# A change to a kernel

A Trainium2 kernel in Tile for eight cores. Each change is traced through the code before it is run; then its result is given, and at the end why.

## The inputs

From the reference program:

~~~python
D_MODEL = 1024
BATCH = 1
SEQ = 1024
DEPTH = 1
D_A = 1024
N_HEADS = 4
HEAD_DIM = D_A // N_HEADS
QK_CONV = 4
CHUNK = 64
D_B = 1024
DW_K = 31
EPS = 1e-6
SPLIT_SIZES = (D_A, D_A, D_A, D_A, N_HEADS, N_HEADS, D_A,
               2 * D_B, D_B,
               D_MODEL, D_MODEL)
N_PROJ = int(sum(SPLIT_SIZES))
SPLIT_POINTS = tuple(int(s) for s in np.cumsum(SPLIT_SIZES)[:-1])
kernel_name = "hybrid_mlstm_conformer_conv_gated_merge"
_first_inputs = setup_float32
_narrow_inputs = setup_float32
_drawn_inputs = setup_float32
def setup_float32(seed: int = 0) -> dict:
    key = jax.random.key(0)
    ks = jax.random.split(key, 16)
    L = DEPTH
    nrm = lambda k, shape, scale: jax.random.normal(k, shape, jnp.float32) * scale
    f_bias = jnp.tile(jnp.linspace(3.0, 6.0, N_HEADS, dtype=jnp.float32), (L, 1))
    b_if = jnp.concatenate([nrm(ks[3], (L, N_HEADS), 0.1),
                            f_bias + nrm(ks[4], (L, N_HEADS), 0.1)], axis=-1)
    return {
        "x": nrm(ks[0], (BATCH, SEQ, D_MODEL), 1.0),
        "norm_g": 1.0 + nrm(ks[1], (L, D_MODEL), 0.02),
        "w_in": nrm(ks[2], (L, D_MODEL, N_PROJ), D_MODEL ** -0.5),
        "b_if": b_if,
        "conv_qk_w": nrm(ks[5], (L, QK_CONV, 2 * D_A), QK_CONV ** -0.5),
        "conv_qk_b": nrm(ks[6], (L, 2 * D_A), 0.02),
        "mhn_g": 1.0 + nrm(ks[7], (L, D_A), 0.02),
        "dw_w": nrm(ks[8], (L, DW_K, D_B), DW_K ** -0.5),
        "dw_b": nrm(ks[9], (L, D_B), 0.02),
        "ln_g": 1.0 + nrm(ks[10], (L, D_B), 0.02),
        "ln_b": nrm(ks[11], (L, D_B), 0.02),
        "w_pa": nrm(ks[12], (L, D_A, D_MODEL), D_A ** -0.5),
        "w_pb": nrm(ks[13], (L, D_B, D_MODEL), D_B ** -0.5),
        "w_out": nrm(ks[14], (L, D_MODEL, D_MODEL), D_MODEL ** -0.5),
        "final_g": 1.0 + nrm(ks[15], (D_MODEL,), 0.02),
    }
def setup_float32(seed=0):
    import zlib
    import numpy as np
    out = dict(_first_inputs(seed))
    spreads = {}
    factors = {'norm_g': 5.851,
     'conv_qk_b': 200.0,
     'mhn_g': 140.405,
     'dw_b': 7.698,
     'ln_g': 133.176,
     'ln_b': 126.552,
     'final_g': 23.367}
    for name, (base, spread) in spreads.items():
        noise = np.random.default_rng([zlib.crc32(name.encode()), seed]).standard_normal(out[name].shape)
        drawn = base * np.exp(spread * noise) if base else spread * noise
        out[name] = __import__('jax').numpy.asarray(drawn.astype(out[name].dtype))
    for name, factor in factors.items():
        out[name] = (out[name] * factor).astype(out[name].dtype)
    return out
def setup_float32(seed=0):
    out = dict(_narrow_inputs(seed))
    wider = {'mhn_g': 4.65, 'ln_g': 4.65, 'ln_b': 4.67, 'final_g': 3.21}
    for name, times in wider.items():
        mean = out[name].mean()
        out[name] = (mean + times * (out[name] - mean)).astype(out[name].dtype)
    return out
def setup_float32(seed=0):
    import zlib
    import numpy as np
    out = dict(_drawn_inputs(seed))
    spreads = {}
    factors = {}
    for name, (base, spread) in spreads.items():
        noise = np.random.default_rng([zlib.crc32(name.encode()), seed]).standard_normal(out[name].shape)
        drawn = base * np.exp(spread * noise) if base else spread * noise
        out[name] = __import__('jax').numpy.asarray(drawn.astype(out[name].dtype))
    for name, factor in factors.items():
        out[name] = (out[name] * factor).astype(out[name].dtype)
    return out
def setup_inputs():
    return {k: jnp.asarray(v).astype(jnp.bfloat16) for k, v in setup_float32(0).items()}
~~~

## The kernel

This version passes the check below.

~~~python
import math
import concourse.bass as bass
from concourse import mybir
from concourse.libnrt import CoreAddress, get_dma_mask_from_physical, logical_to_physical_core_id
from concourse.masks import make_identity
from concourse.kernels.custom_comms.mesh import tile_mesh_allgather_device
BF = mybir.dt.bfloat16
F32 = mybir.dt.float32
ACT = mybir.ActivationFunctionType
OP = mybir.AluOpType
ENG = mybir.EngineType
RG = [list(range(8))]
D = 1024
EPS = 1e-6
PADU = 32
OFF = dict(q=0, k=1024, v=2048, o=3072, i=4096, f=4100, za=4104, a=5128, b=6152, zb=7176, ga=8200, gb=9224)
def input_shard_spec():
    return {}
def route(arm, rank):
    dst = arm.logical - arm.logical % 8 + rank
    src_phys = logical_to_physical_core_id(arm.logical, arm.node_id_4)
    dst_phys = logical_to_physical_core_id(dst, arm.node_id_4)
    peer = CoreAddress.from_physical(dst_phys)
    return peer.pnc, peer.rid, get_dma_mask_from_physical(src_phys, dst_phys)
def kernel(tc, ins, outs):
    nc = tc.nc
    pid = nc.sync.partition_id()
    gpid = nc.gpsimd.partition_id()
    head = gpid // 2
    x = ins["x"][0]
    w_in = ins["w_in"][0].rearrange("(k p) n -> p k n", p=128)
    out = outs[0][0]
    def col(off, n=128):
        return bass.ds(pid * 128 + off, n)
    def gcol(off, n=128):
        return bass.ds(gpid * 128 + off, n)
    with (
        tc.sbuf_pool(name="cst", bufs=1) as cst,
        tc.sbuf_pool(name="wk", bufs=1) as wk,
        tc.sbuf_pool(name="rot", bufs=2) as rot,
        tc.sbuf_pool(name="bigp", bufs=4) as bigp,
        tc.sbuf_pool(name="wp", bufs=8) as wp,
        tc.sbuf_pool(name="f4p", bufs=4) as f4p,
        tc.sbuf_pool(name="t2p", bufs=6) as t2p,
        tc.psum_pool(name="ps", bufs=8) as psp,
        tc.tile_pool(name="drp", bufs=1, space=bass.MemoryType.DRAM) as drp,
        tc.manual_schedule(),
    ):
        def psum(shape=(128, 512), dt=F32):
            return psp.tile(list(shape), dt, name="ps", tag="ps")
        def big(name):
            return bigp.tile([128, 8, D], BF, name=name, tag="big")
        def f4k(name, shape=(128, D)):
            return f4p.tile(list(shape), F32, name=name, tag="f4k")
        def t2(name, shape=(128, D)):
            return t2p.tile(list(shape), BF, name=name, tag="t2")
        ident_f = cst.tile([128, 128], F32, name="ident_f")
        make_identity(nc, ident_f[:])
        ident = cst.tile([128, 128], BF, name="ident")
        nc.vector.tensor_copy(out=ident[:], in_=ident_f[:])
        epst = cst.tile([128, 1], F32, name="epst")
        nc.gpsimd.memset(epst[:], EPS)
        rows8 = lambda t: t[0].rearrange("(k p) -> k p", p=128)
        vrow = wk.tile([8, 128], BF, name="vrow")
        xall = big("xall")
        xt = [xall[:, i, :] for i in range(8)]
        hT = wk.tile([128, 8, D], BF, name="hT")
        W = {}
        def loadx(i):
            nc.sync.dma_start(out=xt[i], in_=x[i * 128 : (i + 1) * 128, :])
        def loadw(n):
            W[n] = wp.tile([128, 8, 128], BF, name=f"w_{n}", tag="w")
            nc.sync.dma_start(out=W[n][:], in_=w_in[:, :, col(OFF[n])])
        def loadbig(n, src):
            t = big(n)
            nc.sync.dma_start(out=t[:], in_=src)
            return t
        nc.scalar.dma_start(out=vrow[:], in_=rows8(ins["norm_g"]))
        loadx(0)
        loadx(1)
        wv = wk.tile([128, 8, 130], BF, name="wv")
        nc.gpsimd.dma_start(out=wv[:, :, 128:129], in_=w_in[:, :, bass.ds(head + OFF["i"], 1)])
        nc.gpsimd.dma_start(out=wv[:, :, 129:130], in_=w_in[:, :, bass.ds(head + OFF["f"], 1)])
        nc.sync.dma_start(out=wv[:, :, 0:128], in_=w_in[:, :, col(OFF["v"])])
        loadx(2)
        loadx(3)
        loadw("q")
        loadx(4)
        loadx(5)
        loadw("k")
        loadx(6)
        loadx(7)
        for n in ("b", "a", "zb", "o", "za"):
            loadw(n)
        km = "(k p) n -> p k n"
        w_ga = loadbig("w_ga", w_in[:, :, OFF["ga"] : OFF["ga"] + D])
        w_gb = loadbig("w_gb", w_in[:, :, OFF["gb"] : OFF["gb"] + D])
        w_pb = loadbig("w_pb", ins["w_pb"][0].rearrange(km, p=128))
        bif_b = wk.tile([128, 2], BF, name="bif_b")
        nc.gpsimd.dma_start(out=bif_b[:, 0:1], in_=ins["b_if"][:, bass.ds(head, 1)].partition_broadcast(128))
        nc.gpsimd.dma_start(out=bif_b[:, 1:2], in_=ins["b_if"][:, bass.ds(head + 4, 1)].partition_broadcast(128))
        vrow2 = wk.tile([32, 128], BF, name="vrow2")
        nc.gpsimd.dma_start(out=vrow2[2:3, :], in_=ins["conv_qk_b"][:, gcol(0)])
        nc.gpsimd.dma_start(out=vrow2[3:4, :], in_=ins["conv_qk_b"][:, gcol(1024)])
        nc.gpsimd.dma_start(out=vrow2[4:8, :], in_=ins["conv_qk_w"][0][:, gcol(0)])
        nc.gpsimd.dma_start(out=vrow2[8:12, :], in_=ins["conv_qk_w"][0][:, gcol(1024)])
        nc.gpsimd.dma_start(out=vrow2[0:1, :], in_=ins["mhn_g"][:, gcol(0)])
        nc.gpsimd.dma_start(out=vrow2[1:2, :], in_=ins["dw_b"][:, gcol(0)])
        nc.gpsimd.dma_start(out=vrow2[12:20, :], in_=rows8(ins["ln_g"]))
        nc.gpsimd.dma_start(out=vrow2[20:28, :], in_=rows8(ins["ln_b"]))
        dwr = wk.tile([128, 128], BF, name="dwr")
        nc.gpsimd.memset(dwr[:], 0.0)
        for i in range(4):
            m0 = 1 if i == 3 else 0
            t0 = 2 - i + 4 * m0
            nc.gpsimd.dma_start(
                out=dwr[32 * i + m0 : 32 * i + 8, :], in_=ins["dw_w"][0][t0 : 31 - i : 4, gcol(0)]
            )
        v1 = wk.tile([128, 8, 129], BF, name="v1")
        nc.gpsimd.memset(v1[:, :, 128:129], 1.0)
        pre = {}
        for n in ("q", "k"):
            pre[n] = t2(f"pre_{n}", (128, 4 + D))
            nc.gpsimd.memset(pre[n][:, 0:4], 0.0)
        ones_f = cst.tile([128, 128], F32, name="ones_f")
        nc.gpsimd.memset(ones_f[:], 1.0)
        tri = cst.tile([128, 128], F32, name="tri")
        nc.gpsimd.affine_select(out=tri[:], in_=ones_f[:], compare_op=OP.is_ge, fill=0.0, base=0, pattern=[[1, 128]], channel_multiplier=-1)
        orow = wk.tile([1, 9], F32, name="orow")
        nc.gpsimd.memset(orow[:], 0.0)
        nsel = cst.tile([8, 8, 128], F32, name="nsel")
        nc.gpsimd.memset(nsel[:], -1.0)
        nc.gpsimd.affine_select(out=nsel[:], in_=nsel[:], compare_op=OP.is_equal, fill=0.0, base=0, pattern=[[-1, 8], [0, 128]], channel_multiplier=1)
        mask = cst.tile([128, 128], F32, name="mask")
        nc.gpsimd.memset(mask[:], 0.0)
        nc.gpsimd.affine_select(out=mask[:], in_=mask[:], compare_op=OP.is_ge, fill=-1e30, base=0, pattern=[[1, 128]], channel_multiplier=-1)
        onesd = cst.tile([128, 128], BF, name="onesd")
        nc.gpsimd.memset(onesd[:], 1.0 / D)
        nhalf = cst.tile([128, 8], F32, name="nhalf")
        nc.gpsimd.memset(nhalf[:], -0.5)
        U4 = wk.tile([128, 4, PADU + D], BF, name="U4")
        nc.gpsimd.memset(U4[:, :, 0 : PADU + 4], 0.0)
        xown = wk.tile([128, D], BF, name="xown")
        nc.gpsimd.dma_start(out=xown[:], in_=x[bass.ds(gpid * 128, 128), :])
        fg = wk.tile([128, D], BF, name="fg")
        nc.gpsimd.dma_start(out=fg[:], in_=ins["final_g"].rearrange("(o n) -> o n", o=1).partition_broadcast(128))
        def rsqrt(o, a, scale, eps, n=1):
            nc.gpsimd.tensor_scalar(out=o, in0=a, scalar1=scale, scalar2=eps, op0=OP.mult, op1=OP.add)
            nc.gpsimd.tensor_tensor(out=o, in0=o, in1=nhalf[:, 0:n], op=OP.pow)
        ss = wk.tile([128, 8], F32, name="ss")
        rstd = wk.tile([128, 8], F32, name="rstd")
        ifT = wk.tile([128, 2, 8], F32, name="ifT")
        xns = {}
        g8 = cst.tile([128, 8], F32, name="g8")
        def norm(i):
            junk = rot.tile([128, D], BF, name="junk")
            c = slice(i, i + 1)
            nc.scalar.activation(out=junk[:], in_=xt[i], func=ACT.Square, accum_out=ss[:, c])
            nc.scalar.activation(out=rstd[:, c], in_=ss[:, c], func=ACT.Sqrt, scale=1.0 / D, bias=epst[:])
            nc.vector.reciprocal(out=rstd[:, c], in_=rstd[:, c])
            xns[i] = rot.tile([128, D], BF, name="xn")
            nc.vector.tensor_scalar(out=xns[i][:], in0=xt[i], scalar1=rstd[:, c], scalar2=None, op0=OP.mult)
        def flip(i):
            pt = psum((128, 8, 128), BF)
            for k in range(8):
                nc.tensor.transpose(pt[:, k, :], xns[i][:, k * 128 : (k + 1) * 128], ident[:])
            nc.vector.tensor_tensor(out=hT[:, :, i * 128 : (i + 1) * 128], in0=pt[:], in1=g8[:].unsqueeze(2).to_broadcast([128, 8, 128]), op=OP.mult)
        def vproj(i):
            p = psum((128, 130))
            for k in range(8):
                nc.tensor.matmul(p[:], lhsT=hT[:, k, i * 128 : (i + 1) * 128], rhs=wv[:, k, :], start=(k == 0), stop=(k == 7))
            nc.scalar.activation(out=v1[:, i, 0:128], in_=p[:, 0:128], func=ACT.Copy)
            nc.vector.tensor_copy(out=ifT[:, :, i], in_=p[:, 128:130])
        def proj(n, h, p=None, k0=0, k1=8):
            if p is None:
                p = psum()
            for k in range(k0, k1):
                nc.tensor.matmul(p[:], lhsT=W[n][:, k, :], rhs=hT[:, k, h * 512 : (h + 1) * 512], start=(k == 0), stop=(k == 7))
            return p
        acc = {n: f4k(f"acc_{n}") for n in ("q", "k")}
        vec = cst.tile([128, 28], F32, name="vec")
        qk = wk.tile([128, 2, D], BF, name="qk")
        qkr = wk.tile([128, 2, D], BF, name="qkr")
        QK = ("q", "k")
        def wc(j, t):
            return vec[:, 4 + 4 * j + t : 5 + 4 * j + t]
        def conv_in(n, h):
            j = QK.index(n)
            c = slice(h * 512, (h + 1) * 512)
            p = proj(n, h)
            nc.scalar.activation(out=pre[n][:, 4 + h * 512 : 4 + (h + 1) * 512], in_=p[:], func=ACT.Copy)
            nc.scalar.activation(out=acc[n][:, c], in_=p[:], func=ACT.Identity, scale=wc(j, 3), bias=vec[:, 2 + j : 3 + j])
        def conv_tap(n, h, t):
            j = QK.index(n)
            c = slice(h * 512, (h + 1) * 512)
            nc.vector.scalar_tensor_tensor(out=acc[n][:, c], in0=pre[n][:, 1 + t + h * 512 : 1 + t + (h + 1) * 512], scalar=wc(j, t), in1=acc[n][:, c], op0=OP.mult, op1=OP.add)
        gps = psum((128, 8), BF)
        nc.tensor.transpose(gps[:], vrow[:], ident[0:8, 0:8])
        nc.vector.tensor_copy(out=g8[:], in_=gps[:])
        norm(0)
        norm(1)
        flip(0)
        norm(2)
        flip(1)
        vproj(0)
        norm(3)
        flip(2)
        vproj(1)
        norm(4)
        flip(3)
        vproj(2)
        norm(5)
        flip(4)
        vproj(3)
        vps = psum((128, 28), BF)
        nc.tensor.transpose(vps[:], vrow2[0:28, :], ident[0:28, 0:28])
        nc.vector.tensor_copy(out=vec[:], in_=vps[:])
        norm(6)
        flip(5)
        vproj(4)
        norm(7)
        flip(6)
        conv_in("q", 0)
        flip(7)
        vproj(5)
        conv_in("k", 0)
        vproj(6)
        vproj(7)
        hTown = wk.tile([128, 8, 128], BF, name="hTown")
        nc.sync.dma_start(out=hTown[:], in_=hT[:, :, bass.ds(pid * 128, 128)])
        w_pa = loadbig("w_pa", ins["w_pa"][0].rearrange(km, p=128))
        bif = wk.tile([128, 2], F32, name="bif")
        gi = wk.tile([128, 8], F32, name="gi")
        gf = wk.tile([128, 8], F32, name="gf")
        gt = wk.tile([128, 8], F32, name="gt")
        lf = wk.tile([128, 8], F32, name="lf")
        cs = wk.tile([128, 8], F32, name="cs")
        nc.vector.tensor_copy(out=bif[:], in_=bif_b[:])
        nc.vector.tensor_scalar(out=gf[:], in0=ifT[:, 1, :], scalar1=bif[:, 1:2], scalar2=None, op0=OP.add)
        nc.vector.scalar_tensor_tensor(out=gt[:], in0=gf[:], scalar=-1.0, in1=gf[:], op0=OP.mult, op1=OP.max)
        nc.scalar.activation(out=gt[:], in_=gt[:], func=ACT.Exp, scale=-1.0)
        nc.scalar.activation(out=gt[:], in_=gt[:], func=ACT.Ln, bias=1.0)
        nc.vector.tensor_scalar(out=gi[:], in0=ifT[:, 0, :], scalar1=bif[:, 0:1], scalar2=None, op0=OP.add)
        for t in (2, 1, 0):
            conv_tap("q", 0, t)
        conv_in("q", 1)
        nc.vector.scalar_tensor_tensor(out=lf[:], in0=gf[:], scalar=0.0, in1=gt[:], op0=OP.min, op1=OP.subtract)
        nc.vector.tensor_tensor_scan(out=cs[:], data0=ones_f[:, 0:8], data1=lf[:], initial=0.0, op0=OP.mult, op1=OP.add)
        nc.vector.tensor_tensor(out=cs[:], in0=cs[:], in1=lf[:], op=OP.subtract)
        conv_in("k", 1)
        fps = psum((128, 8))
        nc.tensor.matmul(fps[:], lhsT=tri[:], rhs=lf[:], start=True, stop=False)
        nc.tensor.matmul(fps[:], lhsT=ones_f[:], rhs=cs[:], start=False, stop=True)
        for t in (2, 1, 0):
            conv_tap("q", 1, t)
        nc.scalar.activation(out=qk[:, 0, :], in_=acc["q"][:], func=ACT.Silu)
        Fc = wk.tile([128, 8], F32, name="Fc")
        nc.vector.tensor_copy(out=Fc[:], in_=fps[:])
        av = wk.tile([128, 8], F32, name="av")
        nc.vector.tensor_tensor(out=av[:], in0=gi[:], in1=Fc[:], op=OP.subtract)
        abias = wk.tile([128, 8], F32, name="abias")
        nc.vector.tensor_scalar(out=abias[:], in0=av[:], scalar1=-math.log(16.0), scalar2=None, op0=OP.add)
        u = t2("u")
        def unit_b(h):
            pb = proj("b", h)
            sb = rot.tile([128, 512], BF, name="sb", tag="half", bufs=3)
            nc.scalar.activation(out=sb[:], in_=pb[:], func=ACT.Tanh, scale=0.5)
            return sb
        def unit_u(h, sb, pa):
            nc.vector.scalar_tensor_tensor(out=u[:, h * 512 : (h + 1) * 512], in0=sb[:], scalar=1.0, in1=pa[:], op0=OP.add, op1=OP.mult)
        sb0 = unit_b(0)
        aps = psum((8, 128))
        nc.tensor.transpose(aps[:], av[:], ident_f[:])
        aT = wk.tile([8, 128], F32, name="aT")
        nc.vector.tensor_copy(out=aT[:], in_=aps[:])
        Mr = wk.tile([8, 128], F32, name="Mr")
        nc.vector.tensor_tensor_scan(out=Mr[:], data0=aT[:], data1=aT[:], initial=0.0, op0=OP.max, op1=OP.max)
        conv_tap("k", 0, 2)
        conv_tap("k", 0, 1)
        pa0 = proj("a", 0, None, 0, 4)
        tps = psum((1, 8))
        nc.tensor.transpose(tps[:], Mr[:, 127:128], ident_f[0:8, 0:8])
        trow = wk.tile([1, 8], F32, name="trow")
        nc.vector.tensor_copy(out=trow[:], in_=tps[:])
        nc.vector.tensor_tensor_scan(out=orow[:, 1:9], data0=trow[:], data1=trow[:], initial=0.0, op0=OP.max, op1=OP.max)
        conv_tap("k", 0, 0)
        conv_tap("k", 1, 2)
        proj("a", 0, pa0, 4, 8)
        ops_ = psum((8, 1))
        nc.tensor.transpose(ops_[:], orow[:, 0:8], ident_f[0:1, 0:1])
        ocol = wk.tile([8, 1], F32, name="ocol")
        nc.vector.tensor_copy(out=ocol[:], in_=ops_[:])
        Mx = wk.tile([8, 128], F32, name="Mx")
        nc.vector.tensor_scalar(out=Mx[:], in0=Mr[:], scalar1=ocol[:], scalar2=None, op0=OP.max)
        conv_tap("k", 1, 1)
        conv_tap("k", 1, 0)
        nc.scalar.activation(out=qk[:, 1, :], in_=acc["k"][:], func=ACT.Silu)
        with tc.collective(replica_groups=RG, shared_outs=[qkr[:]], sems=1, stream="pair") as cc:
            (recv,) = cc.sems
            for arm in tc.SwitchCoreId([ENG.Pool], n=128):
                pnc, rid, m = route(arm, (arm.logical % 8) ^ 1)
                cc.remote_dma(qkr[:], qk[:], remote_sem=recv, pid=pnc, routing_id=rid, dma_engine_mask=m)
                cc.wait_inc(recv, bin(m).count("1"), acquire=[qkr[:]])
        unit_u(0, sb0, pa0)
        ud = drp.tile([128, D], BF, name="ud")
        nc.sync.dma_start(out=ud[:, 0:512], in_=u[:, 0:512])
        sb1 = unit_b(1)
        mps = psum((128, 8))
        nc.tensor.transpose(mps[:], Mx[:], ident_f[0:8, 0:8])
        flo = wk.tile([128, 8], F32, name="flo")
        nc.vector.tensor_tensor(out=flo[:], in0=mps[:], in1=Fc[:], op=OP.add)
        negM = f4k("negM", (128, 8, 128))
        for h in range(2):
            p = psum()
            for b in range(4):
                nc.tensor.matmul(p[:, b * 128 : (b + 1) * 128], lhsT=nsel[:, 4 * h + b, :], rhs=Mx[:], start=True, stop=True)
            nc.vector.tensor_copy(out=negM[:, 4 * h : 4 * h + 4, :], in_=p[:].rearrange("p (b t) -> p b t", b=4))
        pa1 = proj("a", 1)
        unit_u(1, sb1, pa1)
        nc.sync.dma_start(out=ud[:, 512:], in_=u[:, 512:])
        for i in range(4):
            nc.sync.dma_start(out=U4[32 * i : 32 * i + 32, :, PADU + i :], in_=ud[:].rearrange("(j c) t -> c j t", j=4)[:, :, 0 : D - i])
        negMd = f4k("negMd", (128, 8, 128))
        nc.vector.tensor_tensor(out=negMd[:], in0=negM[:], in1=mask[:].unsqueeze(1).to_broadcast([128, 8, 128]), op=OP.add)
        nc.scalar.activation(out=flo[:], in_=flo[:], func=ACT.Exp, scale=-1.0)
        dec = [wk.tile([128, (8 - s) * 128], BF, name=f"dec{s}") for s in range(8)]
        for s in range(7):
            nc.scalar.activation(out=dec[s][:, 128:], in_=negM[:, s + 1 :, :].rearrange("p b t -> p (b t)"), func=ACT.Exp, bias=abias[:, s : s + 1])
        for s in range(8):
            nc.scalar.activation(out=dec[s][:, 0:128], in_=negMd[:, s, :], func=ACT.Exp, bias=abias[:, s : s + 1])
        A1 = wk.tile([128, 8, 256], BF, name="A1")
        for h in range(2):
            p = proj("zb", h)
            nc.scalar.activation(out=A1[:, 4 * h : 4 * h + 4, 128:256], in_=p[:].rearrange("p (b t) -> p b t", b=4), func=ACT.Silu)
        def scores(s, lo, hi):
            p = psum((128, hi - lo))
            nc.tensor.matmul(p[:], lhsT=qk[:, 1, s * 128 : (s + 1) * 128], rhs=qk[:, 0, lo:hi], start=True, stop=False)
            nc.tensor.matmul(p[:], lhsT=qkr[:, 1, s * 128 : (s + 1) * 128], rhs=qkr[:, 0, lo:hi], start=False, stop=True)
            o = s * 128
            nc.vector.tensor_tensor(out=dec[s][:, lo - o : hi - o], in0=p[:], in1=dec[s][:, lo - o : hi - o], op=OP.mult)
        A2 = wk.tile([128, 8, 130], BF, name="A2")
        ssq = wk.tile([128, 8], F32, name="ssq")
        nums = {}
        def values(b0, n):
            p = psum((128, n, 129))
            for b in range(b0, b0 + n):
                for s in range(b + 1):
                    nc.tensor.matmul(p[:, b - b0, :], lhsT=dec[s][:, (b - s) * 128 : (b - s + 1) * 128], rhs=v1[:, s, :], start=(s == 0), stop=(s == b))
            d = p[:, :, 128]
            den = rot.tile([128, 3], F32, name="den")
            nc.vector.tensor_tensor(out=den[:, 0:n], in0=d, in1=flo[:, b0 : b0 + n], op=OP.max)
            nc.vector.scalar_tensor_tensor(out=den[:, 0:n], in0=d, scalar=-1.0, in1=den[:, 0:n], op0=OP.mult, op1=OP.max)
            nc.vector.reciprocal(out=den[:, 0:n], in_=den[:, 0:n])
            hh = rot.tile([128, 3, 128], BF, name="hh")
            nc.vector.tensor_tensor(out=hh[:, 0:n, :], in0=p[:, :, 0:128], in1=den[:, 0:n].unsqueeze(2).to_broadcast([128, n, 128]), op=OP.mult)
            for b in range(b0, b0 + n):
                hj = rot.tile([128, 128], BF, name="hj")
                nc.scalar.activation(out=hj[:], in_=hh[:, b - b0, :], func=ACT.Square, accum_out=ssq[:, b : b + 1])
            nums[b0] = hh
        def emit(b0, n):
            hh = nums[b0]
            pt = psum((128, n, 128), BF)
            for b in range(n):
                nc.tensor.transpose(pt[:, b, :], hh[:, b, :], ident[:])
            nc.vector.scalar_tensor_tensor(out=A2[:, b0 : b0 + n, 0:128], in0=pt[:], scalar=mhg[:], in1=sz[:].rearrange("p (b t) -> p b t", b=8)[:, b0 : b0 + n, :], op0=OP.mult, op1=OP.mult)
        sz = wk.tile([128, D], BF, name="sz")
        mhg = cst.tile([128, 1], F32, name="mhg")
        nc.vector.tensor_scalar(out=mhg[:], in0=vec[:, 0:1], scalar1=0.5, scalar2=None, op0=OP.mult)
        def gate_o(h):
            po = proj("o", h)
            so = rot.tile([128, 512], BF, name="so", tag="half", bufs=3)
            nc.scalar.activation(out=so[:], in_=po[:], func=ACT.Tanh, scale=0.5)
            return so
        def gate_z(h, so):
            pz = proj("za", h)
            za = rot.tile([128, 512], BF, name="za", tag="half", bufs=3)
            nc.scalar.activation(out=za[:], in_=pz[:], func=ACT.Silu)
            nc.vector.scalar_tensor_tensor(out=sz[:, h * 512 : (h + 1) * 512], in0=so[:], scalar=1.0, in1=za[:], op0=OP.add, op1=OP.mult)
        dwT = wk.tile([128, 128], BF, name="dwT")
        dwh = wk.tile([128, 4, 8], F32, name="dwh")
        DW = t2("DW", (128, 32, 32))
        eye32 = cst.tile([128, 32], BF, name="eye32")
        nc.vector.transpose(out=dwT[:], in_=dwr[:])
        for i in range(4):
            nc.vector.tensor_copy(out=eye32[32 * i : 32 * i + 32, :], in_=ident_f[32 * i : 32 * i + 32, 32 * i : 32 * i + 32])
        nc.vector.tensor_scalar(out=dwh[:], in0=dwT[:].rearrange("p (j m) -> p j m", j=4)[:, :, 0:8], scalar1=0.5, scalar2=None, op0=OP.mult)
        nc.vector.tensor_tensor(
            out=DW[:],
            in0=eye32[:].unsqueeze(1).to_broadcast([128, 32, 32]),
            in1=dwh[:].rearrange("p j m -> p (j m)").unsqueeze(2).to_broadcast([128, 32, 32]),
            op=OP.mult,
        )
        def dwconv(h):
            p = psum()
            for m in range(8):
                sh = PADU + h * 512 - 4 * (7 - m)
                for j in range(4):
                    nc.tensor.matmul(p[32 * j : 32 * j + 32, :], lhsT=DW[:, j * 8 + m, :], rhs=U4[:, j, sh : sh + 512], start=(m == 0), stop=(m == 7), tile_position=(0, 32 * j))
            nc.scalar.activation(out=A1[:, 4 * h : 4 * h + 4, 0:128], in_=p[:].rearrange("p (b t) -> p b t", b=4), func=ACT.Identity, bias=vec[:, 1:2])
        so0 = gate_o(0)
        gate_z(0, so0)
        for s in range(4):
            scores(s, s * 128, 512)
        dwconv(0)
        for s in range(4):
            scores(s, 512, D)
        dwconv(1)
        R1 = wk.tile([128, 8, 256], BF, name="R1")
        with tc.collective(replica_groups=RG, shared_outs=[R1[:]], sems=1) as cc:
            (recv,) = cc.sems
            inc = cc.remote_dma_broadcast_einops(R1[:], A1[:], remote_sem=recv, rearrange="R P S F -> S P R F")
            cc.wait_inc(recv, inc, acquire=[R1[:]])
        values(0, 3)
        for s in range(4, 8):
            scores(s, s * 128, D)
        so1 = gate_o(1)
        emit(0, 3)
        values(3, 3)
        gate_z(1, so1)
        values(6, 2)
        emit(3, 3)
        def own(w, rhs, h):
            p = psum((128, 4, 128))
            for j in range(4):
                for k in range(8):
                    nc.tensor.matmul(p[:, j, :], lhsT=w[:, k, (4 * h + j) * 128 : (4 * h + j + 1) * 128], rhs=rhs[:, k, :], start=(k == 0), stop=(k == 7))
            return p
        s4 = lambda h: slice(4 * h, 4 * h + 4)
        tga = wk.tile([128, 8, 128], BF, name="tga")
        tgb = wk.tile([128, 8, 128], BF, name="tgb")
        pga = own(w_ga, hTown, 0)
        emit(6, 2)
        nc.vector.tensor_copy(out=A2[:, :, 128], in_=ssq[:])
        nc.vector.tensor_tensor(out=A2[:, :, 129], in0=ssq[:], in1=A2[:, :, 128], op=OP.subtract)
        R2 = wk.tile([128, 8, 130], BF, name="R2")
        with tc.collective(replica_groups=RG, shared_outs=[R2[:]], sems=1) as cc:
            (recv,) = cc.sems
            inc = cc.remote_dma_broadcast_einops(R2[:], A2[:], remote_sem=recv, rearrange="R P S F -> S P R F")
            cc.wait_inc(recv, inc, acquire=[R2[:]])
        w_out = []
        for k in range(8):
            w = wp.tile([128, D], BF, name=f"w_out{k}", tag="w")
            nc.sync.dma_start(out=w[:], in_=ins["w_out"][0][k * 128 : (k + 1) * 128, :])
            w_out.append(w)
        nc.scalar.activation(out=tga[:, s4(0), :], in_=pga[:], func=ACT.Tanh, scale=0.5)
        bc8 = lambda ap: ap.unsqueeze(1).to_broadcast([128, 8, 128])
        mu = psum((128, 128))
        for k in range(8):
            nc.tensor.matmul(mu[:], lhsT=onesd[:], rhs=R1[:, k, 0:128], start=(k == 0), stop=(k == 7))
        uc = f4k("uc", (128, 8, 128))
        nc.vector.tensor_tensor(out=uc[:], in0=R1[:, :, 0:128], in1=bc8(mu[:]), op=OP.subtract)
        usq = rot.tile([128, 8, 128], BF, name="usq", tag="junk")
        nc.scalar.activation(out=usq[:], in_=uc[:], func=ACT.Square)
        nc.scalar.activation(out=tga[:, s4(1), :], in_=own(w_ga, hTown, 1)[:], func=ACT.Tanh, scale=0.5)
        var = psum((128, 128))
        for k in range(8):
            nc.tensor.matmul(var[:], lhsT=onesd[:], rhs=usq[:, k, :], start=(k == 0), stop=(k == 7))
        urs = wk.tile([128, 128], F32, name="urs")
        nc.scalar.activation(out=urs[:], in_=var[:], func=ACT.Ln, bias=epst[:])
        nc.scalar.activation(out=urs[:], in_=urs[:], func=ACT.Exp, scale=-0.5)
        nc.vector.tensor_tensor(out=uc[:], in0=uc[:], in1=bc8(urs[:]), op=OP.mult)
        pgb = [own(w_gb, hTown, h) for h in range(2)]
        ub = t2("ub", (128, 8, 128))
        for k in range(8):
            nc.scalar.activation(out=ub[:, k, :], in_=uc[:, k, :], func=ACT.Silu, scale=vec[:, 12 + k : 13 + k], bias=vec[:, 20 + k : 21 + k])
        nc.vector.tensor_tensor(out=ub[:], in0=ub[:], in1=R1[:, :, 128:256], op=OP.mult)
        for h in range(2):
            nc.scalar.activation(out=tgb[:, s4(h), :], in_=pgb[h][:], func=ACT.Tanh, scale=0.5)
        s8 = wk.tile([128, 4, 2], F32, name="s8")
        nc.vector.tensor_tensor(out=s8[:].rearrange("p h two -> p (h two)"), in0=R2[:, :, 128], in1=R2[:, :, 129], op=OP.add)
        hs = wk.tile([128, 4], F32, name="hs")
        nc.vector.tensor_tensor(out=hs[:], in0=s8[:, :, 0], in1=s8[:, :, 1], op=OP.add)
        rsqrt(hs[:], hs[:], 1.0 / 256, EPS, 4)
        dg = wk.tile([128, 4, 128], F32, name="dg")
        nc.vector.tensor_tensor(out=dg[:], in0=ident_f[:].unsqueeze(1).to_broadcast([128, 4, 128]), in1=hs[:].unsqueeze(2).to_broadcast([128, 4, 128]), op=OP.mult)
        rb = psum((128, 4, 128))
        nc.tensor.matmul(rb[:], lhsT=ones_f[:], rhs=dg[:], start=True, stop=True)
        oa = t2("oa", (128, 8, 128))
        nc.vector.tensor_tensor(
            out=oa[:].rearrange("p (h two) t -> p h two t", two=2),
            in0=R2[:, :, 0:128].rearrange("p (h two) t -> p h two t", two=2),
            in1=rb[:].unsqueeze(2).to_broadcast([128, 4, 2, 128]),
            op=OP.mult,
        )
        mb = t2("mb", (128, 8, 128))
        for h in range(2):
            nc.vector.scalar_tensor_tensor(out=mb[:, s4(h), :], in0=tgb[:, s4(h), :], scalar=1.0, in1=own(w_pb, ub, h)[:], op0=OP.add, op1=OP.mult)
        mT = t2("mT", (128, 8, 128))
        for h in range(2):
            mt = rot.tile([128, 4, 128], F32, name="mt")
            nc.vector.scalar_tensor_tensor(out=mt[:], in0=tga[:, s4(h), :], scalar=1.0, in1=own(w_pa, oa, h)[:], op0=OP.add, op1=OP.mult)
            nc.vector.tensor_tensor(out=mT[:, s4(h), :], in0=mt[:], in1=mb[:, s4(h), :], op=OP.add)
        zz = f4k("zz")
        zss = wk.tile([128, 2], F32, name="zss")
        pz = [psum(), psum()]
        for kh in range(2):
            for h in range(2):
                for k in range(4 * kh, 4 * kh + 4):
                    nc.tensor.matmul(pz[h][:], lhsT=mT[:, k, :], rhs=w_out[k][:, h * 512 : (h + 1) * 512], start=(k == 0), stop=(k == 7))
        for h in range(2):
            c = slice(h * 512, (h + 1) * 512)
            nc.vector.scalar_tensor_tensor(out=zz[:, c], in0=pz[h][:], scalar=0.5, in1=xown[:, c], op0=OP.mult, op1=OP.add)
            zj = rot.tile([128, 512], BF, name="zj", tag="half", bufs=3)
            nc.scalar.activation(out=zj[:], in_=zz[:, c], func=ACT.Square, accum_out=zss[:, h : h + 1])
        zr = wk.tile([128, 1], F32, name="zr")
        nc.vector.tensor_tensor(out=zr[:], in0=zss[:, 0:1], in1=zss[:, 1:2], op=OP.add)
        rsqrt(zr[:], zr[:], 1.0 / D, EPS)
        y = rot.tile([128, D], BF, name="y", tag="xn")
        nc.vector.scalar_tensor_tensor(out=y[:], in0=zz[:], scalar=zr[:], in1=fg[:], op0=OP.mult, op1=OP.mult)
        Y = big("Y")
        tile_mesh_allgather_device(tc, Y[:], y[:], "R p f -> S p R f", replica_groups=RG)
        for i in range(8):
            nc.sync.dma_start(out=out[i * 128 : (i + 1) * 128, :], in_=Y[:, i, :])
~~~

## The check

Each version is built for the chip and then run in the instruction-level simulator with its race detector on. The run must end, and the outputs must be finite and agree with the reference within bounds. A version can fail by a data race, a semaphore race, a deadlock, NaN or inf, wrong values, a read of memory that it has not written, or a refusal by the build. The simulator fills memory that was never written with NaN and refuses most reads of bytes that still belong to an earlier tile. Tile gives a tile its slot at its first write; tiles of one tag take their slots in the order in which the code first writes them, while other ready work may be reordered; a deadlock over slots is found when the kernel is built.

## Change 1, to the kernel above

~~~diff
--- before.py
+++ after.py
@@ -3,7 +3,6 @@
 from concourse import mybir
 from concourse.libnrt import CoreAddress, get_dma_mask_from_physical, logical_to_physical_core_id
 from concourse.masks import make_identity
-from concourse.kernels.custom_comms.mesh import tile_mesh_allgather_device
 BF = mybir.dt.bfloat16
 F32 = mybir.dt.float32
 ACT = mybir.ActivationFunctionType
@@ -22,6 +21,10 @@
     dst_phys = logical_to_physical_core_id(dst, arm.node_id_4)
     peer = CoreAddress.from_physical(dst_phys)
     return peer.pnc, peer.rid, get_dma_mask_from_physical(src_phys, dst_phys)
+def senders(arm, rank):
+    src = arm.logical - arm.logical % 8 + rank
+    src_phys = logical_to_physical_core_id(src, arm.node_id_4)
+    return bin(get_dma_mask_from_physical(src_phys, logical_to_physical_core_id(arm.logical, arm.node_id_4))).count("1")
 def kernel(tc, ins, outs):
     nc = tc.nc
     pid = nc.sync.partition_id()
@@ -60,6 +63,8 @@
         nc.vector.tensor_copy(out=ident[:], in_=ident_f[:])
         epst = cst.tile([128, 1], F32, name="epst")
         nc.gpsimd.memset(epst[:], EPS)
+        warm = cst.tile([128, 1], F32, name="warm")
+        nc.scalar.activation(out=warm[:], in_=epst[:], func=ACT.Sqrt)
         rows8 = lambda t: t[0].rearrange("(k p) -> k p", p=128)
         vrow = wk.tile([8, 128], BF, name="vrow")
         xall = big("xall")
@@ -79,35 +84,30 @@
         loadx(0)
         loadx(1)
         wv = wk.tile([128, 8, 130], BF, name="wv")
-        nc.gpsimd.dma_start(out=wv[:, :, 128:129], in_=w_in[:, :, bass.ds(head + OFF["i"], 1)])
-        nc.gpsimd.dma_start(out=wv[:, :, 129:130], in_=w_in[:, :, bass.ds(head + OFF["f"], 1)])
+        wif = w_in[:, :, OFF["i"] : OFF["i"] + 8].rearrange("p k (a n) -> p k a n", n=4)
+        for a in range(2):
+            nc.gpsimd.dma_start(out=wv[:, :, 128 + a : 129 + a], in_=wif[:, :, a, bass.ds(head, 1)])
         nc.sync.dma_start(out=wv[:, :, 0:128], in_=w_in[:, :, col(OFF["v"])])
         loadx(2)
         loadx(3)
+        vrow2 = wk.tile([32, 128], BF, name="vrow2")
+        vrow3 = wk.tile([32, 128], BF, name="vrow3")
+        for a in range(2):
+            nc.sync.dma_start(out=vrow2[2 + 4 * a : 6 + 4 * a, :], in_=ins["conv_qk_w"][0][:, col(1024 * a)])
+        nc.sync.dma_start(out=vrow2[0:2, :], in_=ins["conv_qk_b"][0].rearrange("(a n) -> a n", a=2)[:, col(0)])
+        loadx(4)
         loadw("q")
-        loadx(4)
         loadx(5)
-        loadw("k")
         loadx(6)
         loadx(7)
-        for n in ("b", "a", "zb", "o", "za"):
-            loadw(n)
-        km = "(k p) n -> p k n"
-        w_ga = loadbig("w_ga", w_in[:, :, OFF["ga"] : OFF["ga"] + D])
-        w_gb = loadbig("w_gb", w_in[:, :, OFF["gb"] : OFF["gb"] + D])
-        w_pb = loadbig("w_pb", ins["w_pb"][0].rearrange(km, p=128))
+        loadw("k")
         bif_b = wk.tile([128, 2], BF, name="bif_b")
-        nc.gpsimd.dma_start(out=bif_b[:, 0:1], in_=ins["b_if"][:, bass.ds(head, 1)].partition_broadcast(128))
-        nc.gpsimd.dma_start(out=bif_b[:, 1:2], in_=ins["b_if"][:, bass.ds(head + 4, 1)].partition_broadcast(128))
-        vrow2 = wk.tile([32, 128], BF, name="vrow2")
-        nc.gpsimd.dma_start(out=vrow2[2:3, :], in_=ins["conv_qk_b"][:, gcol(0)])
-        nc.gpsimd.dma_start(out=vrow2[3:4, :], in_=ins["conv_qk_b"][:, gcol(1024)])
-        nc.gpsimd.dma_start(out=vrow2[4:8, :], in_=ins["conv_qk_w"][0][:, gcol(0)])
-        nc.gpsimd.dma_start(out=vrow2[8:12, :], in_=ins["conv_qk_w"][0][:, gcol(1024)])
-        nc.gpsimd.dma_start(out=vrow2[0:1, :], in_=ins["mhn_g"][:, gcol(0)])
-        nc.gpsimd.dma_start(out=vrow2[1:2, :], in_=ins["dw_b"][:, gcol(0)])
-        nc.gpsimd.dma_start(out=vrow2[12:20, :], in_=rows8(ins["ln_g"]))
-        nc.gpsimd.dma_start(out=vrow2[20:28, :], in_=rows8(ins["ln_b"]))
+        for a in range(2):
+            nc.gpsimd.dma_start(out=bif_b[:, a : a + 1], in_=ins["b_if"][:, bass.ds(head + 4 * a, 1)].partition_broadcast(128))
+        nc.gpsimd.dma_start(out=vrow3[0:1, :], in_=ins["mhn_g"][:, gcol(0)])
+        nc.gpsimd.dma_start(out=vrow3[1:2, :], in_=ins["dw_b"][:, gcol(0)])
+        nc.gpsimd.dma_start(out=vrow3[2:10, :], in_=rows8(ins["ln_g"]))
+        nc.gpsimd.dma_start(out=vrow3[10:18, :], in_=rows8(ins["ln_b"]))
         dwr = wk.tile([128, 128], BF, name="dwr")
         nc.gpsimd.memset(dwr[:], 0.0)
         for i in range(4):
@@ -116,6 +116,9 @@
             nc.gpsimd.dma_start(
                 out=dwr[32 * i + m0 : 32 * i + 8, :], in_=ins["dw_w"][0][t0 : 31 - i : 4, gcol(0)]
             )
+        for n in ("b", "a", "zb", "o", "za"):
+            loadw(n)
+        km = "(k p) n -> p k n"
         v1 = wk.tile([128, 8, 129], BF, name="v1")
         nc.gpsimd.memset(v1[:, :, 128:129], 1.0)
         pre = {}
@@ -141,9 +144,7 @@
         U4 = wk.tile([128, 4, PADU + D], BF, name="U4")
         nc.gpsimd.memset(U4[:, :, 0 : PADU + 4], 0.0)
         xown = wk.tile([128, D], BF, name="xown")
-        nc.gpsimd.dma_start(out=xown[:], in_=x[bass.ds(gpid * 128, 128), :])
         fg = wk.tile([128, D], BF, name="fg")
-        nc.gpsimd.dma_start(out=fg[:], in_=ins["final_g"].rearrange("(o n) -> o n", o=1).partition_broadcast(128))
         def rsqrt(o, a, scale, eps, n=1):
             nc.gpsimd.tensor_scalar(out=o, in0=a, scalar1=scale, scalar2=eps, op0=OP.mult, op1=OP.add)
             nc.gpsimd.tensor_tensor(out=o, in0=o, in1=nhalf[:, 0:n], op=OP.pow)
@@ -151,6 +152,7 @@
         rstd = wk.tile([128, 8], F32, name="rstd")
         ifT = wk.tile([128, 2, 8], F32, name="ifT")
         xns = {}
+        vps_ = {}
         g8 = cst.tile([128, 8], F32, name="g8")
         def norm(i):
             junk = rot.tile([128, D], BF, name="junk")
@@ -159,7 +161,8 @@
             nc.scalar.activation(out=rstd[:, c], in_=ss[:, c], func=ACT.Sqrt, scale=1.0 / D, bias=epst[:])
             nc.vector.reciprocal(out=rstd[:, c], in_=rstd[:, c])
             xns[i] = rot.tile([128, D], BF, name="xn")
-            nc.vector.tensor_scalar(out=xns[i][:], in0=xt[i], scalar1=rstd[:, c], scalar2=None, op0=OP.mult)
+            eng = nc.gpsimd if i in (3, 5, 7) else nc.vector
+            eng.tensor_scalar(out=xns[i][:], in0=xt[i], scalar1=rstd[:, c], scalar2=None, op0=OP.mult)
         def flip(i):
             pt = psum((128, 8, 128), BF)
             for k in range(8):
@@ -169,6 +172,9 @@
             p = psum((128, 130))
             for k in range(8):
                 nc.tensor.matmul(p[:], lhsT=hT[:, k, i * 128 : (i + 1) * 128], rhs=wv[:, k, :], start=(k == 0), stop=(k == 7))
+            vps_[i] = p
+        def vout(i):
+            p = vps_[i]
             nc.scalar.activation(out=v1[:, i, 0:128], in_=p[:, 0:128], func=ACT.Copy)
             nc.vector.tensor_copy(out=ifT[:, :, i], in_=p[:, 128:130])
         def proj(n, h, p=None, k0=0, k1=8):
@@ -178,18 +184,19 @@
                 nc.tensor.matmul(p[:], lhsT=W[n][:, k, :], rhs=hT[:, k, h * 512 : (h + 1) * 512], start=(k == 0), stop=(k == 7))
             return p
         acc = {n: f4k(f"acc_{n}") for n in ("q", "k")}
-        vec = cst.tile([128, 28], F32, name="vec")
+        vec = cst.tile([128, 10], F32, name="vec")
+        vec3 = cst.tile([128, 18], F32, name="vec3")
         qk = wk.tile([128, 2, D], BF, name="qk")
         qkr = wk.tile([128, 2, D], BF, name="qkr")
         QK = ("q", "k")
         def wc(j, t):
-            return vec[:, 4 + 4 * j + t : 5 + 4 * j + t]
+            return vec[:, 2 + 4 * j + t : 3 + 4 * j + t]
         def conv_in(n, h):
             j = QK.index(n)
             c = slice(h * 512, (h + 1) * 512)
             p = proj(n, h)
             nc.scalar.activation(out=pre[n][:, 4 + h * 512 : 4 + (h + 1) * 512], in_=p[:], func=ACT.Copy)
-            nc.scalar.activation(out=acc[n][:, c], in_=p[:], func=ACT.Identity, scale=wc(j, 3), bias=vec[:, 2 + j : 3 + j])
+            nc.scalar.activation(out=acc[n][:, c], in_=p[:], func=ACT.Identity, scale=wc(j, 3), bias=vec[:, j : j + 1])
         def conv_tap(n, h, t):
             j = QK.index(n)
             c = slice(h * 512, (h + 1) * 512)
@@ -204,31 +211,40 @@
         flip(1)
         vproj(0)
         norm(3)
+        vout(0)
         flip(2)
         vproj(1)
         norm(4)
+        vout(1)
         flip(3)
         vproj(2)
         norm(5)
+        vout(2)
         flip(4)
         vproj(3)
-        vps = psum((128, 28), BF)
-        nc.tensor.transpose(vps[:], vrow2[0:28, :], ident[0:28, 0:28])
+        vps = psum((128, 10), BF)
+        nc.tensor.transpose(vps[:], vrow2[0:10, :], ident[0:10, 0:10])
         nc.vector.tensor_copy(out=vec[:], in_=vps[:])
         norm(6)
+        vout(3)
         flip(5)
         vproj(4)
         norm(7)
+        vout(4)
         flip(6)
         conv_in("q", 0)
         flip(7)
         vproj(5)
+        vout(5)
         conv_in("k", 0)
         vproj(6)
         vproj(7)
+        vout(6)
+        vout(7)
         hTown = wk.tile([128, 8, 128], BF, name="hTown")
         nc.sync.dma_start(out=hTown[:], in_=hT[:, :, bass.ds(pid * 128, 128)])
-        w_pa = loadbig("w_pa", ins["w_pa"][0].rearrange(km, p=128))
+        w_ga = loadbig("w_ga", w_in[:, :, OFF["ga"] : OFF["ga"] + D])
+        w_gb = loadbig("w_gb", w_in[:, :, OFF["gb"] : OFF["gb"] + D])
         bif = wk.tile([128, 2], F32, name="bif")
         gi = wk.tile([128, 8], F32, name="gi")
         gf = wk.tile([128, 8], F32, name="gf")
@@ -320,6 +336,7 @@
         nc.sync.dma_start(out=ud[:, 512:], in_=u[:, 512:])
         for i in range(4):
             nc.sync.dma_start(out=U4[32 * i : 32 * i + 32, :, PADU + i :], in_=ud[:].rearrange("(j c) t -> c j t", j=4)[:, :, 0 : D - i])
+        w_pb = loadbig("w_pb", ins["w_pb"][0].rearrange(km, p=128))
         negMd = f4k("negMd", (128, 8, 128))
         nc.vector.tensor_tensor(out=negMd[:], in0=negM[:], in1=mask[:].unsqueeze(1).to_broadcast([128, 8, 128]), op=OP.add)
         nc.scalar.activation(out=flo[:], in_=flo[:], func=ACT.Exp, scale=-1.0)
@@ -364,8 +381,11 @@
                 nc.tensor.transpose(pt[:, b, :], hh[:, b, :], ident[:])
             nc.vector.scalar_tensor_tensor(out=A2[:, b0 : b0 + n, 0:128], in0=pt[:], scalar=mhg[:], in1=sz[:].rearrange("p (b t) -> p b t", b=8)[:, b0 : b0 + n, :], op0=OP.mult, op1=OP.mult)
         sz = wk.tile([128, D], BF, name="sz")
+        vps3 = psum((128, 18), BF)
+        nc.tensor.transpose(vps3[:], vrow3[0:18, :], ident[0:18, 0:18])
+        nc.vector.tensor_copy(out=vec3[:], in_=vps3[:])
         mhg = cst.tile([128, 1], F32, name="mhg")
-        nc.vector.tensor_scalar(out=mhg[:], in0=vec[:, 0:1], scalar1=0.5, scalar2=None, op0=OP.mult)
+        nc.vector.tensor_scalar(out=mhg[:], in0=vec3[:, 0:1], scalar1=0.5, scalar2=None, op0=OP.mult)
         def gate_o(h):
             po = proj("o", h)
             so = rot.tile([128, 512], BF, name="so", tag="half", bufs=3)
@@ -396,7 +416,7 @@
                 sh = PADU + h * 512 - 4 * (7 - m)
                 for j in range(4):
                     nc.tensor.matmul(p[32 * j : 32 * j + 32, :], lhsT=DW[:, j * 8 + m, :], rhs=U4[:, j, sh : sh + 512], start=(m == 0), stop=(m == 7), tile_position=(0, 32 * j))
-            nc.scalar.activation(out=A1[:, 4 * h : 4 * h + 4, 0:128], in_=p[:].rearrange("p (b t) -> p b t", b=4), func=ACT.Identity, bias=vec[:, 1:2])
+            nc.scalar.activation(out=A1[:, 4 * h : 4 * h + 4, 0:128], in_=p[:].rearrange("p (b t) -> p b t", b=4), func=ACT.Identity, bias=vec3[:, 1:2])
         so0 = gate_o(0)
         gate_z(0, so0)
         for s in range(4):
@@ -417,8 +437,16 @@
         emit(0, 3)
         values(3, 3)
         gate_z(1, so1)
+        mu = psum((128, 128))
+        for k in range(8):
+            nc.tensor.matmul(mu[:], lhsT=onesd[:], rhs=R1[:, k, 0:128], start=(k == 0), stop=(k == 7))
+        bc8 = lambda ap: ap.unsqueeze(1).to_broadcast([128, 8, 128])
         values(6, 2)
         emit(3, 3)
+        uc = f4k("uc", (128, 8, 128))
+        nc.vector.tensor_tensor(out=uc[:], in0=R1[:, :, 0:128], in1=bc8(mu[:]), op=OP.subtract)
+        usq = rot.tile([128, 8, 128], BF, name="usq", tag="junk")
+        nc.scalar.activation(out=usq[:], in_=uc[:], func=ACT.Square)
         def own(w, rhs, h):
             p = psum((128, 4, 128))
             for j in range(4):
@@ -437,42 +465,39 @@
             (recv,) = cc.sems
             inc = cc.remote_dma_broadcast_einops(R2[:], A2[:], remote_sem=recv, rearrange="R P S F -> S P R F")
             cc.wait_inc(recv, inc, acquire=[R2[:]])
+        w_pa = loadbig("w_pa", ins["w_pa"][0].rearrange(km, p=128))
         w_out = []
         for k in range(8):
             w = wp.tile([128, D], BF, name=f"w_out{k}", tag="w")
             nc.sync.dma_start(out=w[:], in_=ins["w_out"][0][k * 128 : (k + 1) * 128, :])
             w_out.append(w)
+        nc.sync.dma_start(out=xown[:], in_=x[bass.ds(pid * 128, 128), :])
+        nc.sync.dma_start(out=fg[:], in_=ins["final_g"].rearrange("(o n) -> o n", o=1).partition_broadcast(128))
         nc.scalar.activation(out=tga[:, s4(0), :], in_=pga[:], func=ACT.Tanh, scale=0.5)
-        bc8 = lambda ap: ap.unsqueeze(1).to_broadcast([128, 8, 128])
-        mu = psum((128, 128))
-        for k in range(8):
-            nc.tensor.matmul(mu[:], lhsT=onesd[:], rhs=R1[:, k, 0:128], start=(k == 0), stop=(k == 7))
-        uc = f4k("uc", (128, 8, 128))
-        nc.vector.tensor_tensor(out=uc[:], in0=R1[:, :, 0:128], in1=bc8(mu[:]), op=OP.subtract)
-        usq = rot.tile([128, 8, 128], BF, name="usq", tag="junk")
-        nc.scalar.activation(out=usq[:], in_=uc[:], func=ACT.Square)
-        nc.scalar.activation(out=tga[:, s4(1), :], in_=own(w_ga, hTown, 1)[:], func=ACT.Tanh, scale=0.5)
         var = psum((128, 128))
         for k in range(8):
             nc.tensor.matmul(var[:], lhsT=onesd[:], rhs=usq[:, k, :], start=(k == 0), stop=(k == 7))
         urs = wk.tile([128, 128], F32, name="urs")
-        nc.scalar.activation(out=urs[:], in_=var[:], func=ACT.Ln, bias=epst[:])
-        nc.scalar.activation(out=urs[:], in_=urs[:], func=ACT.Exp, scale=-0.5)
+        nc.scalar.activation(out=urs[:], in_=var[:], func=ACT.Sqrt, bias=epst[:])
+        nc.vector.reciprocal(out=urs[:], in_=urs[:])
         nc.vector.tensor_tensor(out=uc[:], in0=uc[:], in1=bc8(urs[:]), op=OP.mult)
-        pgb = [own(w_gb, hTown, h) for h in range(2)]
+        pga = own(w_ga, hTown, 1)
         ub = t2("ub", (128, 8, 128))
         for k in range(8):
-            nc.scalar.activation(out=ub[:, k, :], in_=uc[:, k, :], func=ACT.Silu, scale=vec[:, 12 + k : 13 + k], bias=vec[:, 20 + k : 21 + k])
-        nc.vector.tensor_tensor(out=ub[:], in0=ub[:], in1=R1[:, :, 128:256], op=OP.mult)
-        for h in range(2):
-            nc.scalar.activation(out=tgb[:, s4(h), :], in_=pgb[h][:], func=ACT.Tanh, scale=0.5)
+            nc.scalar.activation(out=ub[:, k, :], in_=uc[:, k, :], func=ACT.Silu, scale=vec3[:, 2 + k : 3 + k], bias=vec3[:, 10 + k : 11 + k])
+        nc.scalar.activation(out=tga[:, s4(1), :], in_=pga[:], func=ACT.Tanh, scale=0.5)
+        pgb = [own(w_gb, hTown, h) for h in range(2)]
         s8 = wk.tile([128, 4, 2], F32, name="s8")
         nc.vector.tensor_tensor(out=s8[:].rearrange("p h two -> p (h two)"), in0=R2[:, :, 128], in1=R2[:, :, 129], op=OP.add)
         hs = wk.tile([128, 4], F32, name="hs")
         nc.vector.tensor_tensor(out=hs[:], in0=s8[:, :, 0], in1=s8[:, :, 1], op=OP.add)
         rsqrt(hs[:], hs[:], 1.0 / 256, EPS, 4)
+        nc.vector.tensor_tensor(out=ub[:], in0=ub[:], in1=R1[:, :, 128:256], op=OP.mult)
         dg = wk.tile([128, 4, 128], F32, name="dg")
         nc.vector.tensor_tensor(out=dg[:], in0=ident_f[:].unsqueeze(1).to_broadcast([128, 4, 128]), in1=hs[:].unsqueeze(2).to_broadcast([128, 4, 128]), op=OP.mult)
+        for h in range(2):
+            nc.scalar.activation(out=tgb[:, s4(h), :], in_=pgb[h][:], func=ACT.Tanh, scale=0.5)
+        pb0 = own(w_pb, ub, 0)
         rb = psum((128, 4, 128))
         nc.tensor.matmul(rb[:], lhsT=ones_f[:], rhs=dg[:], start=True, stop=True)
         oa = t2("oa", (128, 8, 128))
@@ -483,14 +508,16 @@
             op=OP.mult,
         )
         mb = t2("mb", (128, 8, 128))
-        for h in range(2):
-            nc.vector.scalar_tensor_tensor(out=mb[:, s4(h), :], in0=tgb[:, s4(h), :], scalar=1.0, in1=own(w_pb, ub, h)[:], op0=OP.add, op1=OP.mult)
+        nc.vector.scalar_tensor_tensor(out=mb[:, s4(0), :], in0=tgb[:, s4(0), :], scalar=1.0, in1=pb0[:], op0=OP.add, op1=OP.mult)
+        nc.vector.scalar_tensor_tensor(out=mb[:, s4(1), :], in0=tgb[:, s4(1), :], scalar=1.0, in1=own(w_pb, ub, 1)[:], op0=OP.add, op1=OP.mult)
         mT = t2("mT", (128, 8, 128))
         for h in range(2):
             mt = rot.tile([128, 4, 128], F32, name="mt")
             nc.vector.scalar_tensor_tensor(out=mt[:], in0=tga[:, s4(h), :], scalar=1.0, in1=own(w_pa, oa, h)[:], op0=OP.add, op1=OP.mult)
             nc.vector.tensor_tensor(out=mT[:, s4(h), :], in0=mt[:], in1=mb[:, s4(h), :], op=OP.add)
+        nc.scalar.activation(out=warm[:], in_=epst[:], func=ACT.Sqrt)
         zz = f4k("zz")
+        zf = f4k("zf")
         zss = wk.tile([128, 2], F32, name="zss")
         pz = [psum(), psum()]
         for kh in range(2):
@@ -502,12 +529,26 @@
             nc.vector.scalar_tensor_tensor(out=zz[:, c], in0=pz[h][:], scalar=0.5, in1=xown[:, c], op0=OP.mult, op1=OP.add)
             zj = rot.tile([128, 512], BF, name="zj", tag="half", bufs=3)
             nc.scalar.activation(out=zj[:], in_=zz[:, c], func=ACT.Square, accum_out=zss[:, h : h + 1])
+        nc.vector.tensor_tensor(out=zf[:, 0:512], in0=zz[:, 0:512], in1=fg[:, 0:512], op=OP.mult)
         zr = wk.tile([128, 1], F32, name="zr")
         nc.vector.tensor_tensor(out=zr[:], in0=zss[:, 0:1], in1=zss[:, 1:2], op=OP.add)
-        rsqrt(zr[:], zr[:], 1.0 / D, EPS)
+        nc.scalar.activation(out=zr[:], in_=zr[:], func=ACT.Sqrt, scale=1.0 / D, bias=epst[:])
+        nc.vector.reciprocal(out=zr[:], in_=zr[:])
         y = rot.tile([128, D], BF, name="y", tag="xn")
-        nc.vector.scalar_tensor_tensor(out=y[:], in0=zz[:], scalar=zr[:], in1=fg[:], op0=OP.mult, op1=OP.mult)
+        nc.scalar.activation(out=y[:, 0:512], in_=zf[:, 0:512], func=ACT.Copy, scale=zr[:])
+        nc.vector.scalar_tensor_tensor(out=y[:, 512:], in0=zz[:, 512:], scalar=zr[:], in1=fg[:, 512:], op0=OP.mult, op1=OP.mult)
         Y = big("Y")
-        tile_mesh_allgather_device(tc, Y[:], y[:], "R p f -> S p R f", replica_groups=RG)
-        for i in range(8):
-            nc.sync.dma_start(out=out[i * 128 : (i + 1) * 128, :], in_=Y[:, i, :])
+        with tc.collective(replica_groups=RG, shared_outs=[Y[:]], sems=1, stream="gather") as cc:
+            (recv,) = cc.sems
+            for arm in tc.SwitchCoreId([ENG.Pool], n=128):
+                r = arm.logical % 8
+                if r:
+                    pnc, rid, m = route(arm, 0)
+                    cc.remote_dma(Y[:, r, :], y[:], remote_sem=recv, pid=pnc, routing_id=rid, dma_engine_mask=m)
+                else:
+                    cc.wait_entry_barrier(synchronizes=[Y[:]])
+                    cc.wait_inc(recv, sum(senders(arm, q) for q in range(1, 8)), acquire=[Y[:]])
+        with tc.If(pid == 0):
+            nc.sync.dma_start(out=out[0:128, :], in_=y[:])
+            for i in range(1, 8):
+                nc.sync.dma_start(out=out[i * 128 : (i + 1) * 128, :], in_=Y[:, i, :])
~~~

### Trace

1. Diff in order.
 - New `senders` helper, and the mesh gather import is dropped.
 - `warm` [128,1] with a Sqrt into it.
 - Gate columns loaded through `wif`.
 - `vrow2` split into `vrow2` (10 rows, sync queue) and `vrow3` (18 rows, Pool queue). `vec` shrinks to 10 columns and `vec3` has 18.
 - Load order changes: `w_ga`, `w_gb`, `w_pb`, `w_pa` later, `xown`/`fg` to sync.
 - `norm` runs its scaling on Pool for i in 3, 5, 7. `vproj` is split into `vproj`/`vout`.
 - `mu`, `uc`, `usq` move ahead of the R2 collective. `urs` uses Sqrt plus reciprocal. `own` calls are reordered and `pga` is rebound.
 - `zf` in tag f4k, a Sqrt-based `zr`, `y` in two halves.
 - The final gather becomes a send to rank 0, with output under `tc.If(pid == 0)`.

2. Gate columns. `wif` covers columns 4096..4103, split (a=2, n=4). a=0 with `head` gives 4096+head, and a=1 gives 4100+head, equal to `OFF["i"]+head` and `OFF["f"]+head`. Each slice is [128,8,1], the shape of `wv[:, :, 128 + a : 129 + a]`. `bif_b` uses `head + 4 * a`, so 0 and 4 as before. Equal bytes.

3. `vrow2` rows. a=0 writes rows 2:6 from columns pid*128, and a=1 writes rows 6:10 from 1024+pid*128. Rows 0:2 hold the two halves of `conv_qk_b`. After `transpose(vps[:], vrow2[0:10, :], ident[0:10, 0:10])`, bias j sits in column j and tap (j,t) in column 2+4j+t. `wc(0,3)` reads column 5 and `wc(1,3)` column 9, the last. All ten rows are written. `col` uses the sync engine's `pid` on sync DMAs, so the register matches the queue.

4. `vrow3` rows: 0 `mhn_g`, 1 `dw_b`, 2:10 `ln_g`, 10:18 `ln_b`. Readers: `vec3[:, 0:1]` for `mhg`, `1:2` in `dwconv`, `2 + k` and `10 + k` in the Silu, whose k=7 ends at columns 9 and 17. The `vec3` copy stands before `mhg` and before the first `dwconv(0)` call. Is any old `vec[:, 12...]` reader left? The diff replaces that line, the `mhg` line, the bias in `conv_in` and the bias in `dwconv`. None remains. Both transposes have an even column count (10, 18), so the pairwise 2-byte writes in the Trainium skill's PSUM page fill whole words.

5. Pool-side `norm`. `eng.tensor_scalar` has SBUF bf16 input and output and an fp32 [128,1] scalar; no PSUM operand, so Pool's ban on PSUM is kept. Each Q7 core handles its own 16 partitions, with `rstd` written by Vector and tracked by Tile. Earlier Pool instructions are DMAs, memsets and selects that wait on nothing produced after `norm(3)`. No cycle.

6. `vproj`/`vout`. `vps_[i]` keeps the bank; order is vproj(0), norm(3), vout(0), flip(2). At most one or two vproj banks stay open besides flip and conv banks: at the end vproj(6), vproj(7), then vout(6), vout(7). Eight slots cover that. Each i from 0 to 7 has exactly one `vout`: 0, 1, 2, 3, 4, then 5, 6, 7. `v1` and `ifT` are therefore complete before `gf`.

7. Tag `big`, 4 slots of 16 KiB, in first-write order: xall 0, w_ga 1, w_gb 2, w_pb 3, w_pa after xall (last read `norm(7)`), Y after w_ga (last read `own(w_ga, hTown, 1)`). No reader of an old tile comes after its replacement. Sync blocks at `hTown` until all of hT is written, yet nothing feeding hT follows on sync: x, q, k and the rest are issued earlier. `w_pb` on sync waits behind U4's loads, which need `u` from Vector; `u` needs only W tiles already loaded.

8. Tag `w`: q, k, b, a, zb, o, za, then eight `w_out`; one fresh slot and seven reused, with all W readers earlier. Tag `f4k`: acc_q, acc_k, negM, negMd, uc, zz, zf. uc replaces acc_q, finished at the q Silu; zz replaces acc_k; zf replaces negM, last read by `negMd` and the `dec` Exps. Tag `t2` keeps its order: pre_q, pre_k, u, DW, ub, oa, mb, mT; mb and mT replace pre_q and pre_k. Space grows by under 1 KiB.

9. Early `mu`. Who writes R1 first? The R1 collective stands before `values(0, 3)`, with `acquire=[R1[:]]`. PE stalls at mu until it lands. Could a peer need something after mu to send its A1? A1 comes from the `zb` projections and `dwconv`, both earlier. No cross-core cycle. A2 needs `emit(6, 2)`, after mu, and its collective follows R1's on Pool.

10. PSUM from there: mu, values(6,2), emit(3,3), pga0, emit(6,2), var, pga1, pgb0, pgb1, pb0, rb, pb1, then pa and pz. `mu` is freed by the `uc` subtract; pga0 by the Tanh issued before var; the name `pga` is rebound after that Tanh. When pb0 is written, open ones are at most pga1, pgb0, pgb1, and ACT frees them in the order Silu(ub), tga, tgb with no wait on pb0. `ub` is multiplied by R1's second half before `pb0 = own(w_pb, ub, 0)`. Clean.

11. Values. `urs = 1/sqrt(var+eps)` equals exp(-0.5 ln). `zr = 1/sqrt(zss/D+eps)` equals the old pow. `y` half 0 is zf*zr with zf = zz*fg, half 1 zz*zr*fg. Is a [128,1] scale on `ACT.Copy` legal? ScalarE computes func(scale*in+bias) with pointer scales; no printed line forbids it for Copy. `warm` reads `epst` after its memset and is itself never read.

12. Gather. Rank r in 1..7 writes `Y[:, r, :]` at rank 0, increments recv by the mask's popcount; rank 0 waits for `sum(senders(arm, q) for q in range(1, 8))`, with masks computed for src q and destination this core, the same pair as `route(arm, 0)` gives on q. Since every increment is needed to reach the total, a partial landing cannot pass. The pair exchange uses the same popcount unit.

13. Can a sender overwrite rank 0's w_ga while it is read? Rank 0 sends nothing, and calls `wait_entry_barrier(synchronizes=[Y[:]])`, which names Y. The existing pair exchange has `remote_dma` with no explicit barrier; the internals of that entry protocol are not printed, and the Trainium skill does not say. The explicit call on the one arm without a send reads as that arm's part in it.

14. Output. Rank 0 writes rows 0:128 from its own `y`, and rows 128..1023 from Y slots 1..7, each sent. Y slot 0 is never written and never read. Whether the check also reads other cores' `out` is not shown; if it did, those would be unwritten. `pid` is on sync, as are all DMAs in the `If`.

15. Forecast: no fault follows from the printed lines. Riskiest access is the remote write into `Y[:, r, :]`, closed by the entry barrier on Y and the full-count `wait_inc` with `acquire=[Y[:]]`. Remaining doubt lies in the unprinted collective rules and the rank-0-only output. A pass is expected.

Verdict before the run: it passes the check (chance of passing: 77 in 100).

### Result

The version passed the check.

## Why change 1 passed

A near version read memory that it had not written, or went out of bounds:

~~~text
concourse.bass_interp.WorkerFailure: Worker process crashed during simulation: 4 (exit code 1)
Worker 4 raised RuntimeError: Attempt to read data for sbuf tensor Y_1591 (id: 155) accessed memory that's potentially conflicting with
- w_ga_469 (line 55, id: 65)
~~~

From that version to this one:

~~~diff
--- before.py
+++ after.py
@@ -549,5 +549,6 @@
                     cc.wait_entry_barrier(synchronizes=[Y[:]])
                     cc.wait_inc(recv, sum(senders(arm, q) for q in range(1, 8)), acquire=[Y[:]])
-        nc.sync.dma_start(out=out[0:128, :], in_=y[:])
-        for i in range(1, 8):
-            nc.sync.dma_start(out=out[i * 128 : (i + 1) * 128, :], in_=Y[:, i, :])
+        with tc.If(pid == 0):
+            nc.sync.dma_start(out=out[0:128, :], in_=y[:])
+            for i in range(1, 8):
+                nc.sync.dma_start(out=out[i * 128 : (i + 1) * 128, :], in_=Y[:, i, :])
~~~

The place most easily broken is the read of `Y` after the gather. Only rank 0 receives anything: each other rank r sends with `cc.remote_dma(Y[:, r, :], y[:], ...)`, and its own copy of `Y` gets no data. `Y` takes a slot of tag `big`, four slots, as the sixth tile written, so it lands on the bytes of `w_ga`.

The near version ran the stores `out=out[i * 128 : (i + 1) * 128, :], in_=Y[:, i, :]` on every core. Its message shows worker 4 reading `Y_1591` while those bytes still belonged to `w_ga_469`: on that core nothing had written `Y`. The line that prevents this is `with tc.If(pid == 0):`, the whole difference between the two versions. The rule comes from the message and the stated check: the simulator refuses most reads of bytes that still belong to an earlier tile, this DMA's read of `Y` included.

On rank 0 the reads hold because `cc.wait_inc(recv, sum(senders(arm, q) for q in range(1, 8)), acquire=[Y[:]])` makes its later reads of `Y` wait for all seven senders. `Y[:, 0, :]` is never received, and rows 0 to 127 come from `y` instead. The kernel before the change could read all of `Y` everywhere, since `tile_mesh_allgather_device` filled it on each core.

On a chip. No chip run of this version is shown, and a pass in the simulator leaves that open.

The trace in hindsight. The forecast was right. Step 14 decided it, saying that rank 0 stores from its own `y` and reads only `Y` slots 1 to 7; it did not say that an unguarded read on other cores would fail.

Step 9 holds: PE does stall at `mu` until `R1` lands. The stall comes from the matmul that reads `R1`, a later read of the acquired buffer; `cc.wait_inc` itself holds no engine.

The pass settles step 14's doubt about rank-0-only output and step 11's about a pointer scale on `ACT.Copy`, both in the simulator only. Step 13 rested on the unprinted entry protocol; the detector reported nothing.

To carry over. When an all-gather becomes a gather to one core, check that every later read of the receive buffer covers only slices that were sent to, or written on, the core that reads them.
